# A change to a kernel

A Trainium2 kernel in raw Bass. Each change is traced through the code before it is run; then its result is given, and at the end why.

## The inputs

From the reference program:

~~~python
D_MODEL = 1024
BATCH = 1
SEQ = 512
DEPTH = 1
CHUNK = 64
HEAD_DIM = 64
RWKV_HEADS = 8
D_RWKV = RWKV_HEADS * HEAD_DIM
DECAY_LORA = 64
ICLR_LORA = 64
DECAY_SCALE = 0.606531
GN_EPS = 64e-5
ATT_HEADS = 8
D_ATT = ATT_HEADS * HEAD_DIM
IDX_HEADS = 8
IDX_DIM = 64
TOPK_MAX = 256
Q_BLOCK = 128
NORM_EPS = 1e-6
N_RWKV_COLS = 3 * D_RWKV + DECAY_LORA + ICLR_LORA + D_RWKV
N_DSA_COLS = 3 * D_ATT + D_ATT + IDX_HEADS * IDX_DIM + IDX_DIM + IDX_HEADS
N_MERGE_COLS = 2 * D_MODEL
N_IN = N_RWKV_COLS + N_DSA_COLS + N_MERGE_COLS
RWKV_SPLITS = (D_RWKV, 2 * D_RWKV, 3 * D_RWKV, 3 * D_RWKV + DECAY_LORA,
               3 * D_RWKV + DECAY_LORA + ICLR_LORA)
DSA_SPLITS = (D_ATT, 2 * D_ATT, 3 * D_ATT, 4 * D_ATT,
              4 * D_ATT + IDX_HEADS * IDX_DIM,
              4 * D_ATT + IDX_HEADS * IDX_DIM + IDX_DIM)
_first_inputs = first_inputs
_narrow_inputs = first_inputs
GRID_W = 64
CTX_LEN = 256
D_MIX = D_MODEL
CONV_CH = D_MIX // 2
CONV_WIDTH = 31
def setup_inputs(seed=0):
    out = dict(first_inputs(seed))
    for name, value in second_inputs(seed + 1).items():
        if name != "x":
            out[name + "_2"] = value
    for name, value in third_inputs(seed + 2).items():
        if name != "x":
            out[name + "_3"] = value
    return out
def setup_inputs(seed=0):
    import zlib
    import numpy as np
    out = dict(_drawn_inputs(seed))
    spreads = {}
    factors = {'q_gain': 5.89,
     'k_gain': 7.6,
     'b_mod_2': 2.92,
     'norm_mix_g_2': 8.0,
     'conv_b_2': 7.84,
     'conv_ln_g_2': 8.0,
     'conv_ln_b_2': 8.0,
     'rpb_2': 8.0,
     'norm_ffn_g_2': 6.184}
    for name, (base, spread) in spreads.items():
        noise = np.random.default_rng([zlib.crc32(name.encode()), seed]).standard_normal(out[name].shape)
        drawn = base * np.exp(spread * noise) if base else spread * noise
        out[name] = jnp.asarray(drawn.astype(out[name].dtype))
    for name, factor in factors.items():
        out[name] = (out[name] * factor).astype(out[name].dtype)
    return out
~~~

## The kernel

This version passes the check below. Parts that the changes do not touch are left out, as marked.

~~~python
from contextlib import ExitStack, nullcontext
import numpy as np
import concourse.bass as bass
from concourse import mybir
F32 = mybir.dt.float32
ALU = mybir.AluOpType
ACT = mybir.ActivationFunctionType
AXX = mybir.AxisListType.X
MUL, ADD, SUB, MAX, MIN = ALU.mult, ALU.add, ALU.subtract, ALU.max, ALU.min
P = 128
T = 512
D = 1024
KD = D // P
TB = T // P
L = 256
# ... lines 16 to 92 left out
        self.nc, self.ctx, self.A, self.plan = nc, ctx, arrays, plan
# ... lines 94 to 96 left out
        self.hT = sb("hT", [P, KD, T])
# ... lines 98 to 103 left out
        self.mstage = sb("modulation_rows", [P, 4, P])
# ... lines 105 to 213 left out
def blocks(w, c0, c1):
    kt = w.shape[0] // P
    width = min(SLOT // kt, 512)
    out = []
    for c in range(c0, c1, width):
        n = min(width, c1 - c)
        out.append(([(w[:, c:c + n].rearrange("(k p) c -> p k c", p=P), 0, n)], kt, n))
    return out
# ... lines 222 to 229 left out
def packed(A, i, parts=1):
# ... lines 231 to 246 left out
def activation_sum(ch, n, source=None):
# ... lines 248 to 252 left out
def activation_sums(ch, source=None):
# ... lines 254 to 256 left out
def seven_tiles(ch, tiles, b, natural, dst, before=None, plain_first=False):
# ... lines 258 to 266 left out
    def add(*steps, after_copy=False):
        def part(v, dve, ps, sig):
            if after_copy:
                v.after(by_act, copied)
            for out, x, op in steps:
                got = ps.rearrange("p (m t) -> p m t", m=2)
                v(dve.tensor_tensor(out, x, got, op), sig if out is steps[-1][0] else None)
        return part
# ... lines 275 to 281 left out
def seven_into_stream(ch, tiles, b, n, source, room, gains=None):
# ... lines 283 to 314 left out
def norm_beside_seven(norm, beside, summed=True):
# ... lines 316 to 322 left out
    beside.add(5, scalar=squares(6, norm.square(0), norm.square(1)), vector=None)
    beside.add(6, scalar=squares(7, norm.square(2), norm.square(3)), vector=norm.gather(1))
    beside.add(7, vector=seq(norm.gather(2), norm.gather(3)))
    beside.add(12, scalar=squares(13, norm.square(4), norm.square(5), norm.square_quarter(0)))
    beside.add(12, vector=seq(norm.gather(4), norm.gather(5)))
# ... lines 328 to 337 left out
def project(ch, nblocks, tiles, ahead=None, extra_sync=None, vector_first=None, vector_after=None, scalar_after=None,
            banks=BANKS, tensor_beside={}, vector_beside={}, scalar_beside={}, norm=None, normed_from=0, order=None, split=None,
            joined=None, early=None):
# ... lines 341 to 505 left out
    ch.used = first + nblocks
def weave(main, side):
    out = []
    for i in range(max(len(main), len(side))):
        out += [x[i] for x in (main, side) if i < len(x)]
    return out
# ... lines 512 to 538 left out
def turn_beside_choice(ch, band, i, m):
    dst, bias, first = band
    n = dst.shape[2]
    def part(a, act, ps, sig):
        for g in range(4):
            a(act.activation(dst[:, g, :], ps[:, 32 * g + first:32 * g + first + n], ACT.Identity, bias=bias[:, g:g + 1]),
              sig if g == 3 else None)
    return (None, "X", m, ch.mstage[:, i, :], T, (part, None))
def copy_to(out):
    return (lambda a, act, ps, sig: a(act.copy(out, ps), sig), None)
def act_to(out, func, **kw):
    return (lambda a, act, ps, sig: a(act.activation(out, ps, func, **kw), sig), None)
def inverse_root(a, act, out, src, scale, eps, done):
    a(act.activation(out, src, ACT.Ln, bias=eps, scale=scale))
    a(act.activation(out, out, ACT.Exp, scale=-0.5), done)
# ... lines 554 to 557 left out
class Norm:
    def __init__(self, ch, src, dst, ntok, gain, shift, bank, sq, room, tag="", order=None, banded=False):
        self.order, self.banded = order or list(range(src.shape[1])), banded
        self.ch, self.src, self.dst, self.n, self.gain, self.bias = ch, src, dst, ntok, gain, shift
# ... lines 562 to 578 left out
    def sum(self, pe):
# ... lines 580 to 603 left out
    def warm(self, a, act):
        a(act.activation(self.ch.sm[:, 188:189], self.ch.eps[:, 3:4], ACT.Ln, bias=self.ch.eps[:, 2:3]))
    def root(self, a, act):
        a.after(self.sums, 1)
        inverse_root(a, act, self.rstd, self.bank, 1.0 / (P * self.kt), self.ch.eps[:, 0:1], self.rooted)
    def add_shift(self, a, act):
# ... lines 610 to 615 left out
    def scale(self, v, dve):
# ... lines 617 to 625 left out
class ChainedNorm:
    def __init__(self, ch, gain, gain2, sq, order):
        self.ch, self.order, self.kt, self.sq = ch, order, KD, sq
# ... lines 629 to 632 left out
        self.rows = sq[0:2, 0, :]
# ... lines 634 to 641 left out
    def warm(self, a, act):
# ... lines 643 to 649 left out
    def sum(self, k):
# ... lines 651 to 670 left out
    def root(self, a, act):
# ... lines 672 to 675 left out
    def add_shift(self, a, act):
# ... lines 677 to 693 left out
    def spread(self, pe):
        pe.wait_ge(self.inverted.sem, self.inverted.at(1))
        for room, r in ((self.both_rooms, self.r2), (self.first_room, self.r1)):
            for i in range(4):
                ins = pe.matmul(room[:, i * P:(i + 1) * P], r[:, i:i + 1].to_broadcast([P, P]), self.ch.m("ident"),
                                start=True, stop=True)
            ins.then_inc(self.spread_out.sem, 1)
        self.spread_out.total += 2
    def scale(self, v, dve):
# ... lines 703 to 714 left out
def seq(*parts):
    def run(*engine):
        for part in parts:
            part(*engine)
    return run
# ... lines 720 to 722 left out
    def add(self, where, tensor=None, scalar=None, vector=None):
        place = int(np.floor(where))
        for parts, key, part in ((self.tensor, where, tensor), (self.scalar, place, scalar),
                                 (self.vector, place, vector)):
            if part:
                parts[key] = seq(parts[key], part) if key in parts else part
    def project(self, ch, nblocks, tiles, **options):
        project(ch, nblocks, tiles, tensor_beside=self.tensor, scalar_beside=self.scalar,
                vector_beside=self.vector, **options)
def beside_stream(norm, n0=0):
# ... lines 733 to 745 left out
def block1_start(ch, block):
    nc, A, ps = ch.nc, ch.A, ch.ps
    got_vec, got_masks, got_rest = ch.counters("vectors_loaded", "masks_loaded", "other_masks_loaded")
    got_x = ch.counters("x_loaded0", "x_loaded1")
    blank, zeroed, conditions, squares, gathered, sums, rooted, rows, staged, turned, ready = ch.counters(
        "rows_blank", "conditions_zeroed", "conditions_ready", "norm_squares", "norm_gathered", "norm_sums", "norm_root", "ada_rows",
        "rows_staged", "rows_turned", "h_ready")
    sq, rstd = ch.slot(4, 2), ch.slot(6)[:, 0, :]
    ada = (0, 1, 4, 5)
    for n, b in enumerate(ada):
        ch.free_at[b] = (rows.sem, rows.at(n + 1))
# ... lines 757 to 768 left out
    def modulation(pe, n):
# ... lines 770 to 772 left out
        for k in range(KD):
            if k == KD // 2:
                ch.block_wait(pe, ada[n])
# ... lines 776 to 780 left out
    def turn(pe, n):
        pe.wait_ge(staged.sem, staged.at(n + 1))
        pe.transpose(ps[:, 6 + n % 2, 0:P], ch.mstage[:, n, :], ch.m("ident")).then_inc(turned.sem, 1)
# ... lines 784 to 815 left out
    def _(act):
# ... lines 817 to 828 left out
        for n in range(4):
            a.after(rows, n + 1)
            a(act.copy(ch.mstage[:, n, :], ps[:, 4 + n % 2, 0:P]), staged)
    @block.vector
    def _(dve):
        v = Line(dve, ch.S["vector_step"])
        v(dve.memset(ch.mstage[:, :, :], 0.0), blank)
        v(dve.memset(ch.csil[:, :, :], 0.0))
        for i, e in enumerate((1e-6, 64e-5, 0.0, 1.0, 1e-30)):
# ... lines 838 to 844 left out
        for k in range(4):
            v(dve.tensor_tensor(ch.hT[:, k, :], ch.xT[:, k, :], rstd, MUL))
        for n, first in enumerate(ADA_ORDER):
            if n == 2:
                for k in range(4, KD):
                    v(dve.tensor_tensor(ch.hT[:, k, :], ch.xT[:, k, :], rstd, MUL))
# ... lines 851 to 856 left out
            else:
                for k in range(i, i + 4):
                    v(dve.tensor_scalar(ch.hT[:, k, :], ch.hT[:, k, :], ch.sm[:, 24 + k:25 + k], ch.mod1[:, k:k + 1],
# ... lines 860 to 865 left out
def block1_rwkv_projection(ch):
# ... lines 867 to 869 left out
    for dst, first, b in outs:
        group = []
        for j in range(1 if first == 12 else 4):
            t4 = tmp[:, (sum(map(len, groups)) + j) % 4, :]
            one_mu, mu = ch.sm[:, 32 + first + j:33 + first + j], ch.v("mu", first + j)
            def part_a(a, act, ps, sig, t4=t4, one_mu=one_mu):
                a(act.activation(t4, ps, ACT.Identity, scale=one_mu, bias=ch.eps[:, 2:3]), sig)
# ... lines 877 to 879 left out
            group.append((b, "T", j * P, ch.hT, T, (part_a, part_v)))
        groups.append(group)
    bands = bands2(ch, 0, 5)
    def rows(i, b):
        return (b, "M", 0, None, T, copy_to(ch.mstage[:, i % 4, :]))
    def turned(i, at):
        return turn_rows(ch, bands[i], i, at)
# ... lines 887 to 890 left out
    beside = Beside()
# ... lines 892 to 894 left out
        beside.project(ch, 16, woven, banks=4, ahead=1, extra_sync=load, joined=block, early=early)
def rwkv_prepare(ch, beside, k_at, r_at, g_at):
# ... lines 897 to 900 left out
    before, cum, inverse = ch.slot(8), ch.slot(5), ch.slot(10)
# ... lines 902 to 938 left out
    def sigmoids(first):
        def part(a, act):
            for j in (first, first + 1):
                for i, (out, bias) in enumerate(((before, "w0"), (key, "a0"))):
                    a.after(products, 2 * j + i + 1)
                    a(act.activation(out[:, j, :], ps[:, 4 + 2 * (j - first) + i, :], ACT.Sigmoid, bias=ch.v(bias, j)),
                      lora_out)
        return part
    def key_roots(a, act):
# ... lines 948 to 950 left out
        a(act.activation(kka, kka, ACT.Exp, scale=-0.5), roots)
    def exponents(a, act):
        a.after(cml_ready, 1)
        a(act.activation(inverse, cum, ACT.Exp, scale=-1.0), exps)
# ... lines 955 to 1001 left out
def rwkv_within_chunks(ch):
# ... lines 1003 to 1007 left out
    place = {h: q for q, h in enumerate(order)}
# ... lines 1009 to 1025 left out
    with nullcontext(ch.block) as block:
        @block.tensor
        def _(pe):
# ... lines 1029 to 1031 left out
            def turn_rows():
                i = next(rows_left, None)
                if i is None:
# ... lines 1035 to 1172 left out
def rwkv_chain(ch):
# ... lines 1174 to 1230 left out
    beside = Beside()
    beside.add(-1, seq(key_values(0), write_state(0), key_values(1)), None, update)
    places = [-0.5, -0.25, 0.25, 0.5, 1.0, 1.25, 1.75, 1.75, 2.25, 2.25, 2.75, 2.75, 3]
    for c in range(1, 8):
        beside.add(places[2 * c - 2], read_state(c))
        if c < 7:
            beside.add(places[2 * c - 1], write_state(c) if c == 6 else seq(write_state(c), key_values(c + 1)))
    tiles = [(0, "N", s * P, ch.hT, T, copy_to(v_keys[:, s, :])) for s in range(4)]
    beside.project(ch, 1, tiles, banks=2, ahead=4)
def rwkv_output(ch):
# ... lines 1241 to 1251 left out
    def pair_grams(j):
        def part(pe):
            for i, key in enumerate((bT, kdT)):
# ... lines 1255 to 1267 left out
    def pair_output(j):
        def part(pe):
# ... lines 1270 to 1278 left out
            for s in range(4):
                cols = slice(s * P, (s + 1) * P)
                for i, rows_of in enumerate((u, vN)):
# ... lines 1282 to 1330 left out
    def take_roots(a, act):
        for j in range(4):
            a.after(sums, 5 + j)
            a(act.activation(sq[j], ps[:, B0 + j, :], ACT.Ln, bias=ch.eps[:, 1:2], scale=1.0 / HD))
        for j in range(4):
            a(act.activation(sq[j], sq[j], ACT.Exp, scale=-0.5), roots)
        a(act.activation(gate, gate, ACT.Silu), roots)
    beside = Beside()
# ... lines 1339 to 1343 left out
    beside.add(4, seq(*[mean(j) for j in range(4)]), None, centre)
    beside.add(4.5, None, square)
    beside.add(4.5, seq(*[square_mean(j) for j in range(4)]), take_roots, finish)
    tiles = [(3 * b, "T", j * P, ch.hT, T, copy_to(dst[:, j, :])) for b, dst in ((0, q), (1, k)) for j in range(4)]
    beside.project(ch, 4, tiles, banks=2, ahead=1)
def head_norm(ch, beside, places, tiles, mask, width, bank, sq, rt, eps_col=0):
# ... lines 1350 to 1365 left out
    def root(i):
        def part(a, act):
# ... lines 1368 to 1370 left out
            a(act.activation(rt[:, i % 4, :], ps[:, bank + i % 2, :], ACT.Sqrt, bias=ch.eps[:, eps_col:eps_col + 1],
                             scale=1.0 / width), roots)
        return part
    def scale(i):
# ... lines 1375 to 1381 left out
    for i, n in enumerate(places[:len(tiles)]):
        beside.add(n, total(i), root(i), scale(i))
        if i + 1 < len(tiles):
            beside.add(n, None, square(i + 1))
class Attention:
    def __init__(self, ch, units, scale, bank, width, room, sinks=False):
        self.ch, self.units, self.scale, self.sinks = ch, units, scale, sinks
# ... lines 1389 to 1401 left out
        self.turns = self.N + 5
        self.group, g = [], 0
        for u in units:
            self.group.append(g)
            g += u["close"] is not None
# ... lines 1407 to 1411 left out
    def score(self, pe, i):
        if i < self.N:
            u = self.units[i]
            if i >= 2:
                pe.wait_ge(self.softened.sem, self.softened.at(i - 1))
                if self.units[i - 2]["plain"]:
                    pe.wait_ge(self.plain_scaled.sem, self.plain_scaled.at(i - 1))
            for k, c0 in u["keys"]:
                n = k.shape[-1] if len(k.shape) == 2 else k.shape[-1] * k.shape[-2]
                ins = pe.matmul(self.score_banks(i)[:, c0:c0 + n], u["q"], k, start=True, stop=True)
            ins.then_inc(self.scores.sem, 1)
            self.scores.total += 1
    def tensor(self, i):
        def part(pe):
            if i == 0:
                self.score(pe, 0)
            self.score(pe, i + 1)
# ... lines 1429 to 1438 left out
            if 3 <= i < self.N + 3:
# ... lines 1440 to 1444 left out
                for t, val in enumerate(vs):
# ... lines 1446 to 1450 left out
    def vector(self, i):
        def part(v, dve):
            if i < self.N:
# ... lines 1454 to 1460 left out
                for n, (b, c0, w) in enumerate(u["biases"]):
                    v(dve.scalar_tensor_tensor(s[:, c0:c0 + w], both[:, c0:c0 + w], self.sign * self.scale, b, MUL,
# ... lines 1463 to 1479 left out
            if i >= 5 and self.units[i - 5]["close"] is not None:
# ... lines 1481 to 1483 left out
    def scale_plain(self, a, act, i):
        if i < self.N and self.units[i]["plain"]:
# ... lines 1486 to 1488 left out
            for c0, w in self.units[i]["plain"]:
                a(act.mul(self.S[i % 3][:, c0:c0 + w], self.score_banks(i)[:, c0:c0 + w],
                          self.sign * self.scale), self.plain_scaled)
    def scalar(self, i):
        def part(a, act):
# ... lines 1494 to 1501 left out
            if i < self.N:
# ... lines 1503 to 1506 left out
                a(act.activation(s, s, ACT.Exp, bias=stat[:, 1:2], scale=self.sign, accum_out=stat[:, 2:3]), self.expd)
            self.scale_plain(a, act, i + 1)
        return part
    def spread(self, beside, places, first=0):
        for n, i in enumerate(range(first, self.turns)):
            beside.add(places[min(n, len(places) - 1)], self.tensor(i), self.scalar(i), self.vector(i))
class PairAttention:
    def __init__(self, ch, pairs, scale, bank, rooms, cols, lag=2, between={}, sets=1):
        self.ch, self.pairs, self.scale, self.bank, self.sets = ch, pairs, scale, bank, sets
# ... lines 1516 to 1525 left out
        self.turns = self.N + lag + 3
        self.group, g = [], 0
        for u in pairs:
            self.group.append(g)
            g += u["close"] is not None
# ... lines 1531 to 1534 left out
    def score(self, pe, i):
        if i < self.N:
            u = self.pairs[i]
            if i >= self.sets:
                pe.wait_ge(self.softened.sem, self.softened.at(2 * (i + 1 - self.sets)))
            for c0, k0, n in u["keys"]:
                for a in range(2):
                    ins = pe.matmul(self.scored(i, a)[:, c0:c0 + n], u["q"][a], u["k"][a][:, k0:k0 + n], start=True,
                                    stop=True)
            ins.then_inc(self.scores.sem, 1)
            self.scores.total += 1
# ... lines 1546 to 1567 left out
                                    stop=t == n - 1)
            if part == parts - 1:
                ins.then_inc(self.summed.sem, 1)
                self.summed.total += 1
    def tensor(self, i):
# ... lines 1573 to 1580 stand in the diff
            self.values(pe, j - 1, 0, parts)
            self.turn(pe, j, 1)
            if parts == 2:
                self.values(pe, j - 1, 1, parts)
        return part
    def vector(self, i):
        def part(v, dve):
            if i < self.N:
# ... lines 1589 to 1592 left out
                for a in range(2):
# ... lines 1594 to 1597 left out
                    v(dve.tensor_tensor_reduce(S, got, b, -self.scale, 3e38, ADD, MIN, self.st[:, 2 * (i % 3) + a, 1:2]),
# ... lines 1599 to 1609 left out
            if c >= 0 and self.pairs[c]["close"] is not None:
# ... lines 1611 to 1613 left out
    def scalar(self, i, between=None):
        def part(line, act):
            for a in range(2):
# ... lines 1617 to 1622 left out
                    line(act.copy(self.pT[2 * (j % 2) + a][:, 0:n], self.turned_to(a)[:, 0:n]), self.copied)
                if i < self.N:
                    x, stat = self.S[2 * (i % self.depth) + a][:, 0:self.pairs[i]["cols"]], self.st[:, 2 * (i % 3) + a, :]
                    line.after(self.softened, 2 * i + a + 1)
                    line(act.activation(x, x, ACT.Exp, bias=stat[:, 1:2], scale=-1.0, accum_out=stat[:, 2:3]), self.expd)
# ... lines 1628 to 1634 stand in the diff
            beside.add(max(np.ceil(where) - 1, -1) if i < len(places) else where, vector=self.vector(i))
def halves(n0, n1):
    return [n + h for n in range(n0, n1) for h in (-0.5, 0)]
def dsa_projection(ch):
    iq, ik = ch.slot(5), ch.slot(6)
# ... lines 1640 to 1654 left out
    tiles = [(0, "T", j * P, ch.hT, T, copy_to(iq[:, j, :])) for j in range(4)]
    keyed = (keys_and_weights, None)
    tiles += [(1, "T", 0, ch.hT, T, keyed)]
    tiles, n = modulated(ch, tiles, 2, bands2(ch, 5, 10))
    beside = Beside()
    weights_at = next(i for i, t in enumerate(tiles) if t[5] == keyed)
# ... lines 1661 to 1664 left out
    beside.project(ch, n, tiles, banks=6)
def dsa_scores(ch):
    ps = ch.ps
    iq, ik, score = ch.slot(5), ch.slot(6), ch.slot(8)
# ... lines 1669 to 1672 left out
    def tensor(pe):
        for i, (s, h) in enumerate(units):
# ... lines 1675 to 1680 left out
    def scalar(a, act):
        for i, (s, h) in enumerate(units):
# ... lines 1683 to 1686 left out
            a(act.activation(rel[:, i % 4, 0:n], ps[:, 4 + i % 4, 0:n], ACT.Relu, scale=HD ** -0.5), relus)
    def row(s):
        def part(v, dve):
            for h in range(8):
# ... lines 1691 to 1694 left out
                if h == 0:
                    v(dve.tensor_scalar(score[:, s, 0:n], rel[:, i % 4, 0:n], w, None, MUL), added)
                else:
                    v(dve.scalar_tensor_tensor(score[:, s, 0:n], rel[:, i % 4, 0:n], w, score[:, s, 0:n], MUL, ADD),
                      added)
        return part
    return tensor, scalar, seq(*[row(s) for s in range(1, 4)])
def dsa_select(ch):
    score, bias = ch.slot(8), ch.slot(7)
    best = ch.sm[:, 152:160]
    def run(v, dve):
        v(dve.tensor_copy(bias[:, 0, 0:P], ch.m("adm")))
        for s in range(1, 4):
            n = P * (s + 1)
            row = score[:, s, 0:n]
# ... lines 1710 to 1715 left out
def dsa_attention(ch, tiles):
    q, k, v, gate, bias, out = (ch.slot(9), ch.slot(10), ch.slot(4), ch.slot(3), ch.slot(7), ch.slot(11))
    pairs, both = [], (slice(0, 64), slice(64, 128))
    for j in range(4):
        for s in range(4):
            n = P * (s + 1)
            def close(line, dve, ps, sig, j=j):
                line(dve.tensor_tensor(out[:, j, :], ps, gate[:, j, :], MUL), sig)
            pairs.append(dict(
                q=[q[rows, j, s * P:(s + 1) * P] for rows in both], k=[k[rows, j, 0:n] for rows in both], keys=[(0, 0, n)],
                bias=[bias[:, s, 0:n]] * 2, biased=n, cols=n,
                v=[[v[:, t, (2 * j + a) * HD:(2 * j + a + 1) * HD] for t in range(s + 1)] for a in range(2)],
# ... lines 1728 to 1734 stand in the diff
    block1_rwkv_projection(ch)
    rwkv_within_chunks(ch)
    rwkv_chain(ch)
    rwkv_output(ch)
    dsa_projection(ch)
# ... lines 1740 to 1750 stand in the diff
    tiles = []
    for b in range(2):
        for j in range(4):
            def part(v, dve, ps, sig, n=4 * b + j):
                v(dve.tensor_tensor(merged[:, n, :], ps, ga[:, n, :], MUL), sig)
            tiles.append((b, "T", j * P, y, T, (None, part)))
# ... lines 1757 to 1759 left out
    tiles, beside, opened = [], Beside(), ch.counter("f_sigmoids")
    ch.counter("h_sums")
    beside.add(-1, vector=seq(weight_sum(ch, own - 4, 0), weight_sum(ch, own - 4, 1), activation_sum(ch, 0), activation_sum(ch, 1),
                              weight_sum(ch, own - 4, 2), activation_sum(ch, 2), weight_sum(ch, own - 4, 3), activation_sum(ch, 3)))
    for b in range(2):
        dst = quarters(gb[:, 4 * b:4 * b + 4, :])
        seven_tiles(ch, tiles, b, False, dst, plain_first=b == 0)
        for n, quarter in ([(1, 0), (4, 3), (5, 1), (6, 2)] if b == 0 else quarters_done(b)):
            beside.add(7 * b + n, scalar=silu_quarter(ch, dst[quarter], 6 * b + n, ACT.Sigmoid, opened))
    tiles = [t[0:3] + (ch.hT,) + t[4:] for t in tiles]
# ... lines 1770 to 1778 left out
            tiles.append((2 + b, "T", j * P, yb, T, (None, part)))
    beside.project(ch, 4, tiles)
    tiles = []
# ... lines 1782 to 1784 left out
    norm = Norm(ch, ch.xT, ch.hT, T, [ch.sm[:, 24 + i:25 + i] for i in range(8)],
                [ch.mod2[:, i, 0:1] for i in range(8)], 7, ch.slot(0), ch.slot(10), order=STREAM_DONE, banded=True)
    context = Norm(ch, ctxT, hcT, L, [ch.sm[:, 32 + i:33 + i] for i in range(8)],
                   [ch.mod2[:, i, 1:2] for i in range(8)], 6, ch.slot(3), ch.slot(4), "context_")
    aux = ch.counter("aux_loaded")
    beside = Beside()
# ... lines 1791 to 1795 left out
    def context_squares(a, act):
        a.after(aux, 16)
        seq(*[context.square(k) for k in range(8)])(a, act)
    context_gathers = seq(*[context.gather(k) for k in range(1, 7)])
    beside.add(-1, vector=seq(activation_sums(ch, merged), block2_gains(ch)))
    for n in range(4):
# ... lines 1802 to 1808 stand in the diff
    w, m = A["w_in"], blocks(A["w_mod_2"], 0, 6144)
    ada = [packed(A, i, 2) for i in (0, 1, 4, 5)] + [blocks(A["w_ada"], c, c + 512)[0] for c in (2048, 2560)]
    lora, k, r = [packed(A, i) for i in (2, 3, 6)]
    v, g = [blocks(w, c0, c1)[0] for c0, c1 in ((1024, 1536), (1664, 2176))]
# ... lines 1813 to 1819 stand in the diff
    def part(v, dve):
        for o, j, c, g in ((24, 8, 0, "norm_mix_g_2"), (32, 8, 1, "norm_mix_g_2"), (40, 32, 0, "norm_ffn_g_2")):
            v(dve.scalar_tensor_tensor(ch.sm[:, o:o + 8], ch.mod2[:, j:j + 8, c], 1.0, ch.v(g, 0, 8), ADD, MUL))
    return part
def conv_taps(ch, vpad, y, j):
    def run(v, dve):
# ... lines 1826 to 1834 left out
def conv_norm(ch, y, sq, room, bank):
    ps = ch.ps
    mean, rstd = room[:, 0, :], room[:, 1, :]
    sums, centred, squares, root, made = ch.counters("cn_sums", "cn_centred", "cn_squares", "cn_root", "cn_made")
# ... lines 1839 to 1856 left out
    def scale(v, dve):
        v.after(root, 1)
# ... lines 1859 to 1864 left out
    def take_root(a, act):
        a.after(sums, 2)
        inverse_root(a, act, rstd, ps[:, bank, :], 1.0 / 512, ch.eps[:, 0:1], root)
    def finish(a, act):
        for j in range(4):
            a.after(centred, 5 + j)
            a(act.activation(y[:, j, :], sq[:, j, :], ACT.Silu, bias=ch.v("conv_ln_b_2", j),
                             scale=ch.v("conv_ln_g_2", j)), made)
    return (total, square_total), (square, take_root, finish), (centre, scale)
# ... lines 1874 to 1889 left out
def neighbourhood_attention(ch, block, finish_convolution):
# ... lines 1891 to 1894 left out
    def load(sp):
        softened = att.softened
# ... lines 1897 to 1903 left out
    for j in range(4):
        def close(line, dve, ps, sig, j=j):
            line(dve.tensor_copy(by_token(out[:, j, :]), by_band(ps)), sig)
        for s, (group, near) in enumerate(((0, v[0:2]), (1, shifted[0:2]), (3, shifted[1:3]), (4, v[2:4]))):
# ... lines 1908 to 1917 left out
    ch.free_at[block] = (multiplied.sem, multiplied.at(2))
# ... lines 1919 to 1930 left out
            a(act.copy(v[4 + s], ch.ps[:, 7 - s, :]), there)
        return part
    def context_there(pe):
        pe.wait_ge(there.sem, there.at(2))
    between = {i: context_products(i // 2, i % 2) for i in range(4)}
    between[4] = context_there
# ... lines 1937 to 1942 stand in the diff
            beside.add(-1, scalar=context_copy(i - 1))
    beside.project(ch, 0, [], extra_sync=load)
def value_tiles(ch):
    v = ch.slot(3, 2)
    return ([v[:, t, :] for t in range(6)],
            [v[:, 6, :], v[:, 7, :], ch.slot(1, 2).rearrange("p a t -> p (a t)")[:, 3072:3584]])
def block2_mixer(ch, norm):
# ... lines 1950 to 1963 left out
    tiles = [(0, "T", j * P, hcT, L, copy_to(k[:, j, T:T + L])) for j in range(4)]
# ... lines 1965 to 1967 left out
    for j in range(4):
        tiles.append((1, "T", j * P, ch.hT, T, copy_to(a_[:, j, :])))
        def part_a(a, act, ps, sig, j=j):
            a(act.activation(sig_g[:, j, :], ps, ACT.Sigmoid), sig)
        def part_v(v_, dve, ps, sig, j=j):
            v_(dve.tensor_tensor(by_token(vpad[:, j, 15:15 + T]), by_band(a_[:, j, :]), by_band(sig_g[:, j, :]), MUL), sig)
        tiles.append((2, "T", j * P, ch.hT, T, (part_a, part_v)))
    tiles += [(0, "T", j * P, ch.hT, T, copy_to(k[:, j, 0:T])) for j in range(4)]
    tiles += [(3, "T", j * P, ch.hT, T, copy_to(q[:, j, :])) for j in range(4)]
# ... lines 1977 to 1984 left out
    tiles += [(4, "N", s * P, ch.hT, T, (take_values(s), None)) for s in range(4)]
    (total, square_total), (square, take_root, finish), (centre, scale) = conv_norm(ch, y, ch.slot(5), ch.slot(6), 7)
    vector_beside = {5 + 2 * j: conv_taps(ch, vpad, y, j) for j in range(4)}
    project(ch, 5, tiles, banks=7, vector_first=clear_ends,
            vector_after=seq(clear_context_bias(ch, norm), scale_table(ch, 0), scale_table(ch, 1), centre, scale), norm=norm,
# ... lines 1990 to 1992 left out
    both, tiles, out = ch.slot(7, 2), [], ch.used
    for b in range(2):
        seven_into_stream(ch, tiles, b, 4 * b, both, ch.slot(3)[:, b, :], [ch.mod2[:, 16 + n, 0:1] for n in range(8)])
    norm = Norm(ch, ch.xT, None, T, None, None, 7, ch.slot(4), ch.slot(5), order=STREAM_DONE)
# ... lines 1997 to 2015 left out
    beside = Beside()
    norm_beside_seven(norm, beside, summed=False)
    first_sums = [activation_sum(ch, n, both) for n in (0, 1)] + [weight_sum(ch, out, n) for n in (0, 1)]
    last_sums = [x for n in (2, 3) for x in (activation_sum(ch, n, both), weight_sum(ch, out, n))]
    beside.add(-1, scalar=warm_root, vector=seq(*first_sums, *last_sums))
# ... lines 2021 to 2024 left out
    beside.add(5, vector=seq(weigh, gain_pairs))
    with nullcontext(ch.block) as block:
        beside.project(ch, 2, tiles, banks=6, ahead=RING + 1, extra_sync=load)
        ch.keep_parts(ch.ring[:, 3, :], [ch.spare[:, 0:2048], ch.spare[:, 2048:4096]])
        rows = route(ch, norm, block, len(tiles))
        return experts(ch, block, *rows)
def router_views(ch):
    row = ch.mstage[:, :, :].rearrange("p a c -> p (a c)")
# ... lines 2033 to 2035 left out
def affinity_views(ch):
    row = ch.mstage[:, :, :].rearrange("p a c -> p (a c)")
# ... lines 2038 to 2040 left out
def route(ch, norm, block, ntiles):
# ... lines 2042 to 2047 left out
    logit, root = ch.slot(4)[:, 3, :], norm.rstd[0:2, :]
# ... lines 2049 to 2054 left out
    (quarter_logits, quarters_taken, logits, roots, roots_turned, inverted, turned, copied, softmax_steps, expd, aff_turned,
     spread, taken, chosen, chosen_turned, marked, counted) = ch.counters(
# ... lines 2057 to 2066 left out
    def _(pe):
# ... lines 2068 to 2093 left out
        for s in range(4):
            ins = pe.transpose(ps[:, 0, 2 * s:2 * s + 2], root[:, s * P:(s + 1) * P], ch.m("ident")[0:2, 0:2])
# ... lines 2096 to 2106 left out
        ins.then_inc(spread.sem, 1)
# ... lines 2108 to 2121 left out
        for sig, n in ((quarter_logits, 1), (turned, 8), (logits, 1), (roots_turned, 1), (aff_turned, 1), (spread, 1),
# ... lines 2123 to 2125 left out
    def _(act):
        a = Line(act, ch.S["scalar_step"])
        def copy_rows(n):
            a.after(turned, n + 1)
            a(act.activation(hN[:, n // 2, (n % 2) * 512:(n % 2 + 1) * 512], ps[:, 2 + n % 3, :], ACT.Identity,
                             scale=rstd[:, n // 2:n // 2 + 1], bias=ch.eps[:, 2:3]), copied)
        a.after(norm.sums, 1)
        a(act.activation(root, norm.bank[0:2, :], ACT.Sqrt, bias=ch.eps[0:2, 0:1], scale=1.0 / D), roots)
# ... lines 2134 to 2140 left out
        a.after(spread, 1)
# ... lines 2142 to 2171 left out
def experts(ch, block, rows_there, gains_there):
# ... lines 2173 to 2175 left out
    oh = ch.mstage[:, 2:4, :].rearrange("p a c -> p (a c)").rearrange("p (s c) -> p s c", c=CAP)
# ... lines 2177 to 2181 left out
    rows = ch.slot(4)[:, 1, :]
# ... lines 2183 to 2187 left out
    norm = ChainedNorm(ch, ch.v("norm_final_g_2", 0, 8), ch.v("norm_g_even_3", 0, 8), ch.slot(0), LAST_ORDER)
# ... lines 2189 to 2205 left out
    def halves(e):
        return ((0, slice(0, 256)), (7, slice(256, 512))) if e == 0 else ((0, slice(0, 512)),)
# ... lines 2208 to 2211 left out
    def _(pe):
        def gather(e):
# ... lines 2214 to 2219 left out
            for bank, c in halves(e):
# ... lines 2221 to 2226 left out
        def turn_gathered(e):
            for i, (bank, c) in enumerate(halves(e)):
# ... lines 2229 to 2345 left out
        norm.sum(0)(pe)
# ... lines 2347 to 2349 left out
    def _(act):
        a = Line(act, ch.S["scalar_step"])
        def take_gathered(e):
            for i, (bank, c) in enumerate(halves(e)):
# ... lines 2354 to 2373 left out
        norm.warm(a, act)
# ... lines 2375 to 2379 left out
    def _(dve):
# ... lines 2381 to 2391 left out
        def modulated_rows(e):
            for i, (bank, c) in enumerate(halves(e)):
# ... lines 2394 to 2405 left out
        def add(e, some=range(8)):
            for i in some:
                n = (LAST_ORDER if e == E_ - 1 else scatter_order)[i]
                v.after(scattered, 8 * e + i + 1)
                v(dve.scalar_tensor_tensor(ch.xT[:, n, :], ps[:, scatter_banks(e, i // 2)[i % 2], :],
                                           ch.mod2[:, 40 + n, 0:1], ch.xT[:, n, :], MUL, ADD), added)
# ... lines 2412 to 2440 left out
    ch.used = first + 12 * E_
# ... lines 2442 to 2444 left out
def block2_mixer_plan(A):
    w = blocks(A["w_in_2"], 0, 2560)
    return [w[3], w[0], w[1], w[2], w[4]] + blocks(A["w_out_2"], 0, D)
def block2_plan(A):
    out = block2_mixer_plan(A)
    for e in range(E_):
# ... lines 2451 to 2454 left out
        for i in range(4):
# ... lines 2456 to 2458 left out
            else:
                rows = [A["w_down_2"][e, j * 512:(j + 1) * 512, i // 2 * 512:(i // 2 + 1) * 512] for j in (i % 2 * 2, i % 2 * 2 + 1)]
                out.append(([(w.rearrange("(p t) c -> p t c", t=4), 4 * j, 512) for j, w in enumerate(rows)], 8, 512))
    return out
def even_gating(ch, beside, n0):
# ... lines 2464 to 2471 left out
    loaded, var_ready, root, normed, mixed, gated = ch.counters(
# ... lines 2473 to 2483 left out
    def layer_norm(s):
        def part(line, dve):
            if s == 0:
                line.after(root, 1)
# ... lines 2488 to 2493 left out
    def deviation(a, act):
        a.after(var_ready, 1)
        a(act.activation(mv[:, :, 1], mv[:, :, 1], ACT.Sqrt, bias=ch.eps[:, 0:1]), root)
# ... lines 2497 to 2523 left out
    beside.add(1, scalar=deviation)
# ... lines 2525 to 2527 left out
def window_attention(ch):
    q, kv, gate = ch.slot(9, 2), ch.slot(11), ch.slot(2, 2)
    k, v = kv[:, 0:2, :], kv[:, 2:4, :].rearrange("p a t -> p (a t)").rearrange("p (s c) -> p s c", c=256)
    band = ch.slot(7).rearrange("p a t -> p (a t)")
    dist, mask = band[:, 0:384], band[:, 384:768]
    bias = [band[:, 768 + i * 384:768 + (i + 1) * 384] for i in range(2)]
    loaded = ch.counter("bias_loaded")
    def load(sp):
        sp.dma_start(band[:, 0:768], ch.A["band"]).then_inc(loaded.sem, 16)
# ... lines 2537 to 2556 left out
    tiles = [(b, "T", j * P, ch.hT, T, act_to(gate[:, 4 * b + j, :], ACT.Silu)) for b in range(2) for j in range(4)]
# ... lines 2558 to 2561 left out
    beside = Beside()
    att = Attention(ch, units, P ** -0.5, bank=3, width=1, room=ch.slot(4, 2), sinks=True)
    att.spread(beside, halves(0, 2) + [2, 2.5, 3] + sorted(halves(4, 8) + [4, 6] + [*range(8, 22)] + [8.5, 11.5, 14.5, 17.5, 19.5]))
    for n in range(4):
        beside.add(n, vector=activation_sum(ch, n, a_out))
# ... lines 2567 to 2569 left out
    beside.project(ch, 4, tiles, banks=3, extra_sync=load)
def share_tiles(ch, source, per, nblocks):
    tiles = []
# ... lines 2573 to 2576 left out
            tiles.append((b, "T", j * P, source, T, (None, part)))
    return tiles
def add_to_stream(ch, source, per, nblocks, norm, vector={}, scalar_first=nothing, **options):
    tensor, scalar, gathers = beside_stream(norm)
    tensor[-1] = options.pop("tensor_first", nothing)
    scalar[-1] = seq(scalar_first, norm.warm)
    project(ch, nblocks, share_tiles(ch, source, per, nblocks), banks=7, tensor_beside=tensor, scalar_beside=scalar,
            vector_beside=both(vector, gathers), **options)
# ... lines 2585 to 2587 left out
def silu_quarter(ch, x, done, function=ACT.Silu, sig=None):
# ... lines 2589 to 2593 left out
def even_start(ch, norm, raw, raws, block):
# ... lines 2595 to 2598 left out
    tiles = []
    first = ch.used
    beside = Beside()
# ... lines 2602 to 2616 left out
        tiles.append((0, "T", j * P, raw, T, (None, part)))
# ... lines 2618 to 2620 left out
    beside.add(-1 + 4 / KD, seq(norm.sum(1), norm.sum(2)))
    beside.add(-1 + 5 / KD, norm.sum(3))
    beside.add(-1 + 6 / KD, seq(norm.sum(4), norm.sum(5)))
    beside.add(-1 + 7 / KD, seq(norm.sum(6), norm.sum(7)))
    beside.add(2 / KD, norm.turn)
    beside.add(7 / KD, norm.spread)
# ... lines 2627 to 2632 left out
    for i, (dst, natural) in enumerate(dsts):
        b, n0 = i + 1, 4 + 7 * i
        seven_tiles(ch, tiles, b, natural, quarters(dst, natural), plain_first=b == 1)
# ... lines 2636 to 2642 left out
    beside.project(ch, 6, tiles, banks=6, norm=norm, normed_from=4, order=[2, 4, 3, 5, 0, 1], joined=block)
    return norm
def even_layer(ch):
    u = ch.slot(0, 2)
    tiles = []
    q, kv = ch.slot(9, 2), ch.slot(11)
    vb = kv[:, 2:4, :].rearrange("p a t -> p (a t)").rearrange("p (s c) -> p s c", c=256)
    tiles = []
    for b in range(2):
        seven_tiles(ch, tiles, b, False, quarters(q[:, 4 * b:4 * b + 4, :]))
    tiles += [(2, "T", j * P, ch.hT, T, copy_to(kv[:, j, :])) for j in range(2)]
    tiles += [(2, ("N", 256, 512), s * P, ch.hT, T, copy_to(vb[:, s, :])) for s in range(4)]
    beside = Beside()
# ... lines 2656 to 2658 left out
    beside.project(ch, 3, tiles, banks=4, extra_sync=load)
    window_attention(ch)
    bounds, gates = odd_bounds(ch)
    heads, first, tiles = ch.slot(2, 2), ch.used, []
# ... lines 2663 to 2665 left out
    norm = Norm(ch, ch.xT, ch.hT, T, [ch.v("norm_g_odd_3", i) for i in range(8)], None, 7, ch.slot(9), ch.slot(0),
                order=STREAM_DONE)
    beside = Beside()
    norm_beside_seven(norm, beside)
    beside.add(-1, scalar=seq(gates, norm.warm), vector=seq(activation_sums(ch, heads), bounds))
# ... lines 2671 to 2673 left out
    beside.project(ch, 2, tiles, banks=7)
    return norm
def odd_bounds(ch):
    differences = ch.counter("bounds_differences")
    def subtract(v, dve):
        for i, n in enumerate(("hgrn_gamma_fwd_3", "hgrn_gamma_bwd_3")):
            v(dve.tensor_tensor(ch.sm[:, 16 * i:16 * i + 16], ch.v(n, 16, 16), ch.v(n, 0, 16), SUB), differences)
    def gate(a, act):
        a.after(differences, 2)
        a(act.activation(ch.sm[:, 32:64], ch.sm[:, 0:32], ACT.Sigmoid, scale=-1.0))
        a(act.activation(ch.sm[:, 0:32], ch.sm[:, 0:32], ACT.Sigmoid))
# ... lines 2685 to 2692 left out
def head_scaled(ch, v, dve, h, done):
    root = head_roots(ch)[1][:, 4 * h:4 * h + 4].unsqueeze(2).to_broadcast([P, 4, P])
    out, got = (x.rearrange("p (s v) -> p s v", v=P) for x in (ch.slot(8)[:, h, :], ch.ps[:, 3 + h % 2, :]))
    v(dve.tensor_tensor(out, got, root, MUL), done)
def odd_tail(ch, G):
# ... lines 2698 to 2705 left out
    def root(a, act):
        inverse_root(a, act, roots, sums, 1.0 / P, ch.eps[:, 0:1], rooted)
    def scale(h):
# ... lines 2709 to 2733 left out
def odd_group(ch, G, norm, block):
# ... lines 2735 to 2758 left out
    tiles = []
    seven_tiles(ch, tiles, 0, False, quarters(F), plain_first=not G)
# ... lines 2761 to 2767 left out
    def gates(d, quarter, done):
# ... lines 2769 to 2889 left out
    def root(h):
# ... lines 2891 to 2946 left out
    beside = Beside()
# ... lines 2948 to 2971 left out
        beside.add(where, scalar=part)
    for i in range(7):
        beside.add(chain[i], vector=step(i))
# ... lines 2975 to 2982 left out
        beside.add(where, vector=part)
# ... lines 2984 to 2994 left out
def odd_layer(ch, norm):
    for G in range(4):
        odd_group(ch, G, norm if G == 0 else None, ch.block if G else None)
    roots, scale, turn, gate, heads = odd_tail(ch, 3)
# ... lines 2999 to 3003 left out
    norm = even_layer(ch)
# ... lines 3005 to 3019 left out
        ch = Chip(nc, ctx, A, plan(A))
# ... lines 3021 to 3029 left out
    rows = out.rearrange("(k p) t -> p k t", p=P)
# ... lines 3031 to 3075 left out
    rows = [np.broadcast_to(np.asarray(inputs[n]).reshape(1, -1), (P, np.asarray(inputs[n]).size))
            for n in ("gmlp_ln_g_3", "gmlp_ln_b_3", "gmlp_b_s_3")]
# ... lines 3078 to 3082 left out
def kernel(**inputs):
# ... lines 3084 to 3087 left out
    A = {n: nc.dram_tensor("in_" + n, a.shape, F32, kind="ExternalInput").ap() for n, a in arrays.items()}
# ... lines 3089 to 3092 left out
~~~

## The check

Each version is built for the chip and then run in the instruction-level simulator with its race detector on. The run must end, and the outputs must be finite and agree with the reference within bounds. A version can fail by a data race, a semaphore race, a deadlock, NaN or inf, wrong values, a read of memory that it has not written, or a refusal by the build. The simulator fills memory that was never written with NaN and refuses most reads of bytes that still belong to an earlier tile.

## Change 1, to the kernel above

~~~diff
--- before.py
+++ after.py
@@ -1573,8 +1573,6 @@
         j = i - self.lag
         parts = 2 if self.lag > 2 and i + 1 >= self.N else 1
         def part(pe):
-            if i == 0:
-                self.score(pe, 0)
             self.between.get(i, nothing)(pe)
             self.score(pe, i + 1)
             self.turn(pe, j, 0)
@@ -1628,7 +1626,10 @@
             if between:
                 between(line, act)
         return part
-    def spread(self, beside, places):
+    def first_score(self, pe):
+        self.score(pe, 0)
+    def spread(self, beside, places, opening=None):
+        beside.add(places[0] if opening is None else opening, self.first_score)
         for i in range(self.turns):
             where = places[min(i, len(places) - 1)]
             beside.add(where, self.tensor(i), self.scalar(i))
@@ -1728,7 +1729,7 @@
                 col=s * P, close=close if s == 3 else None))
     beside = Beside()
     att = PairAttention(ch, pairs, HD ** -0.5, 3, [ch.slot(0, 2).rearrange("p k t -> p (k t)"), ch.spare[:, :]], T)
-    att.spread(beside, [-1] * 2 + halves(0, 8))
+    att.spread(beside, [-0.25, 0.25, 0.5, 0.75, 1, 1.25] + halves(2, 8), opening=-1)
     beside.project(ch, 2, tiles, banks=3)
 def block1(ch):
     A = ch.A
@@ -1740,11 +1741,12 @@
     score_tensor, score_scalar, score_vector = dsa_scores(ch)
     gate, ga = ch.slot(3), ch.slot(5, 2)
     gates = [(0, "T", j * P, ch.hT, T, act_to(gate[:, j, :], ACT.Silu)) for j in range(4)]
-    tiles = [(2 * i + 1, "T", j * P, ch.hT, T, act_to(ga[:, 4 * i + j, :], ACT.Sigmoid)) for i in range(2) for j in range(4)]
+    tiles = [(b, "T", j * P, ch.hT, T, act_to(ga[:, 4 * i + j, :], ACT.Sigmoid)) for i, b in enumerate((1, 4)) for j in range(4)]
     bands = gate_bands(ch) + bands2(ch, 10, 12)
-    rows = [(b, "M", 0, None, T, copy_to(ch.mstage[:, i, :])) for i, b in enumerate((2, 4, 5, 6))]
-    tiles = gates + tiles[0:4] + rows[0:1] + tiles[4:8] + rows[1:4]
-    tiles += [turn_beside_choice(ch, band, i, m) for i, (band, m) in enumerate(zip(bands, (8, 13, 14, 15)))]
+    rows = [(b, "M", 0, None, T, copy_to(ch.mstage[:, i, :])) for i, b in enumerate((2, 3, 5, 6))]
+    turns = [turn_beside_choice(ch, band, i, m) for i, (band, m) in enumerate(zip(bands, (8, 9, 13, 15)))]
+    tiles = (gates + tiles[0:4] + rows[0:2] + turns[0:1] + tiles[4:5] + turns[1:2] + rows[2:3] + tiles[5:6] + rows[3:4]
+             + turns[2:3] + tiles[6:7] + turns[3:4] + tiles[7:8])
     project(ch, 7, tiles, banks=4, tensor_beside={-1: score_tensor}, scalar_beside={-1: score_scalar},
             vector_beside={-1: score_vector}, vector_after=dsa_select(ch))
     merged, gb, y, yb, tmp = ga, ch.slot(0, 2), ch.slot(2), ch.slot(11), ch.slot(9)
@@ -1802,7 +1804,8 @@
         beside.add(1 + n, vector=weight_sum(ch, own + 1, n))
     beside.add(2, scalar=context_squares)
     beside.add(3, vector=context_gathers)
-    beside.add(4, context.sum, seq(context.root, context.add_shift, norm.warm), context.scale)
+    beside.add(5, context.sum)
+    beside.add(4, None, seq(context.root, context.add_shift, norm.warm), context.scale)
     beside.project(ch, 2, tiles, banks=6, extra_sync=load)
     return norm
 def block1_plan(A):
@@ -1813,7 +1816,7 @@
     return ([ada[0], ada[1], lora, k, ada[2], ada[3], r, m[0], m[1], v, m[2], g, m[3], m[4], None, None]
             + blocks(w, 3200, 3712) + blocks(w, 2176, 2688) + [None, None] + blocks(w, 2688, 3200)
             + weave(blocks(w, 4224, 4736) + joined(w, [(4736, 4808)]), m[5:10]) + blocks(w, 3712, 4224)
-            + weave(blocks(w, 4808, 5832), ada[4:6]) + m[10:12] + blocks(A["w_a_out"], 0, 1024)
+            + blocks(w, 4808, 5320) + ada[4:6] + blocks(w, 5320, 5832) + m[10:12] + blocks(A["w_a_out"], 0, 1024)
             + blocks(w, 5832, 6856) + blocks(A["w_b_out"], 0, 1024)
             + blocks(A["w_o"], 0, 1024))
 def block2_gains(ch):
@@ -1937,6 +1940,7 @@
     att = PairAttention(ch, pairs, HD ** -0.5, 0, [ch.hT[:, :, :].rearrange("p k t -> p (k t)"), ch.spare[:, :]], T,
                         lag=3, between=between, sets=2)
     beside = Beside()
+    beside.add(-1, att.first_score)
     for i in range(att.turns):
         beside.add(-1, att.tensor(i), att.scalar(i, finish_convolution if i == 0 else None), att.vector(i))
         if 1 <= i < 3:
~~~

### Trace

1. The diff, hunk by hunk.
 - `PairAttention.tensor`: `self.score(pe, 0)` leaves turn 0.
 - `first_score` and `spread(..., opening=None)`: score 0 becomes its own tensor part. It touches `scores` and the score banks.
 - `dsa_attention`: places become `[-0.25, 0.25, 0.5, 0.75, 1, 1.25] + halves(2, 8)`, opening at -1.
 - `block1`, seven-block projection: `ga` blocks (1,3) become (1,4); row blocks (2,4,5,6) become (2,3,5,6); turns are interleaved, with `m` values (8,9,13,15).
 - Norm at the end of `block1`: `context.sum` moves on TensorE from key 4 to key 5. The scalar and vector parts stay at 4.
 - `block1_plan`: the weave becomes `w[4808:5320]`, `ada[4:6]`, `w[5320:5832]`.
 - `neighbourhood_attention`: adds `beside.add(-1, att.first_score)`.

2. Plan against tiles. The old weave gave block 1 = w, 2 = ada[4], 3 = w, 4 = ada[5], 5 and 6 = m[10:12]. The new list gives 1 = w, 2 = ada[4], 3 = ada[5], 4 = w, 5 and 6 = m[10:12]. Block 0 is `blocks(w, 3712, 4224)`. The tiles use `enumerate((1, 4))` for `ga` and (2,3,5,6) for rows. Each name meets its weights, and 7 blocks remain. `blocks(w, 4808, 5320)` is 512 columns with kt = 8, the same width as the first half of the old 1024-column call. The later plan entries keep their indices.

3. Is each `m` still the tile that makes the row? Old order: gates 0-3, `ga` 4-7, row 8, `ga` 9-12, rows 13-15, turns 16-19. Old `m` was (8,13,14,15), which are exactly the row tile indices. New order: gates 0-3, `ga` 4-7, rows 8 and 9, turn 10, `ga` 11, turn 12, row 13, `ga` 14, row 15, turn 16, `ga` 17, turn 18, `ga` 19. Rows sit at 8, 9, 13, 15, as the new tuple says. Turns 10, 12, 16, 18 all follow their rows. The total is 20 in both. Each row i writes `mstage[:, i, :]`, a different quarter, so row 2 at tile 13 cannot overwrite what turn 1 reads.

4. Could an interleaved turn deadlock TensorE and ScalarE? Turn 10 needs the copy of tile 8. ScalarE empties tiles in order, and tiles 8 and 9 are already issued. With four banks, tile 10 takes bank 2, last used by tile 6. Turn 12 takes bank 0 and needs tile 9 copied; turn 16 needs tile 13; turn 18 needs tile 15. Every wait points backwards.

5. Does the ring release block 4 too soon? Last uses are now: block 0 at 3, 1 at 7, 2 at 8, 3 at 9, 5 at 13, 6 at 15, 4 at 19. Blocks no longer finish in numeric order, so one shared completion count would free block 4's slot at tile 13. The printed bookkeeping is per block: `ch.free_at[b] = (rows.sem, rows.at(n + 1))` and `ch.free_at[block] = (multiplied.sem, multiplied.at(2))`. The lines in `project` that fill it are left out. What is printed is a pair for each block, which permits out-of-order finishing. Blocks 5 and 6 are needed while 4 is live; 4, 5 and 6 together want three slots, and `ch.ring[:, 3, :]` shows at least four. With four, block 5 waits for block 1 and block 6 for block 2, both finished by tile 8. No cycle.

6. Does `ga` = slots 5 and 6 hit `iq`/`ik`? Those are read by `score_tensor` at -1. ScalarE's relus at -1 consume the scores, and the first `ga` write is tile 4, later in the same strict FIFO queue. Unaffected by the reordering.

7. Attention places. Old list: -1, -1, -0.5, 0, 0.5, 1, then 1.5 onward. `halves(2, 8)` = 1.5, 2, ..., 7, twelve entries, so the new list also has 18 and turns 6 to 20 are unchanged. Vector places, `max(ceil(where)-1, -1)`: turn 0 gives -1; turns 1 to 4 (0.25, 0.5, 0.75, 1) give 0; turn 5 gives 1; turns 6 and 7 give 1. They are monotone.

8. Waits, first trips. `score(pe, 0)` at key -1 increments `scores`. Vector(0) at -1 softens unit 0. Tensor(0) at -0.25 calls `score(1)`, which waits for `softened.at(2)`, met by vector(0). Tensor(1) at 0.25 waits for 4, from vector(1) at place 0, behind the evacuation of tile 0, whose issue on TensorE is already complete. Tensor(2) at 0.5 waits for 6, tensor(3) at 0.75 for 8, tensor(4) at 1 for 10, all from vectors at place 0. Vector(4) itself needs score 4, issued by tensor(3) at 0.75. TensorE needs the evacuation of tile 1 only at tile 4 (three banks), beyond key 1. A middle trip, turn 7 at 2, and the last trips at 7 are as before.

9. Are quarter keys looked up? A dropped part would hang everything behind `softened`. The tiles multiply `y` with four k steps, so -0.25 is -1 + 3/4, 0.25 is 1/4 and 0.75 is 3/4. The lookup is left out, but this same kind of tile already takes half keys, `rwkv_chain` uses -0.25 and 1.75, and `even_start` uses `-1 + 7 / KD`. Each new value is an exact binary fraction on a k boundary. Nothing printed drops it.

10. `first_score` before turn 0. In the neighbourhood version both have key -1, and `seq(parts[key], part)` runs score 0, then `between`, then score 1: the old sequence. For the dsa version score 0 opens at -1, before tile 0. `self.scores.total` is still raised once per unit. Score banks start at 3 while projection uses 0 to 2. No other `PairAttention` construction is printed.

11. `context.sum` at 5 against its readers at 4. ScalarE's `context.root` waits for sums, VectorE's `context.scale` for the root. TensorE must reach key 5, after tile 5. With `banks=6`, tiles 0 to 5 use banks 0 to 5 and need no evacuation of tile 4; tile 6 needs only tile 0's. Inputs to the sum are the gathers at vector place 3 and the squares at scalar place 2, already before place 4. Does block 1 need weight sums held up behind `context.scale`? They are added at places 1 to 4 before the context part, so the one at 4 precedes it in `seq`, and block 1 starts at tile 7. Norm bank 7 and context bank 6 are outside 0 to 5. The circle is not closed.

12. Weighing. No wait points forward into its own waiter, and the block numbers and `m` values agree with the new order. The riskiest access is the reload of block 4's ring slot while tiles 14, 17 and 19 still read it; the per-block `ch.free_at[b]` pairs close it as far as is printed. The forecast is a pass, with residual risk in the unseen `project` body.

Verdict before the run: it passes the check (chance of passing: 82 in 100).

### Result

The version passed the check. It also gave the right result on a Trainium2 chip.

## Why change 1 passed

A near version deadlocked:

~~~text
DeadlockException: Deadlock detected!
simulate(): machine quiescent with 13 timeline(s) still parked — deadlock:
  Core 0: ACT waits for DVE, DVE waits for PE, PE waits for ACT.
  Core 0: ACT is stuck at I-7770 (Activation, kernel.py:1625): scores_scaled (Sem172) is 62 and must be >= 63. DVE I-21117 (ISA, kernel.py:1596) would add 1, but comes 2 instructions after I-8057, where DVE is stuck; 33 more instructions would add to it.
  Core 0: DVE is stuck at I-8057 (EventSemaphore, just before kernel.py:1596): scores (Sem171) is 31 and must be >= 32. PE I-14132 (Matmult, kernel.py:1421) would add 1, but comes 3071 instructions after I-7492, where PE is stuck; 32 more instructions would 
~~~

From that version to this one:

~~~diff
--- before.py
+++ after.py
@@ -1941,4 +1941,5 @@
                         lag=3, between=between, sets=2)
     beside = Beside()
+    beside.add(-1, att.first_score)
     for i in range(att.turns):
         beside.add(-1, att.tensor(i), att.scalar(i, finish_convolution if i == 0 else None), att.vector(i))
~~~

The change removes `if i == 0: self.score(pe, 0)` from `PairAttention.tensor`, so each user must now issue unit 0's score. `dsa_attention` does it through `spread(..., opening=-1)`. `neighbourhood_attention` builds its own loop without `spread`, and `beside.add(-1, att.first_score)` before that loop is what keeps it right. `seq(parts[key], part)` places it before turn 0's `between` and `self.score(pe, i + 1)`, the old order.

The near version differs only by lacking that line. Its units loop over four `j` and four `s`, 16 pairs, like the 16 of `dsa_attention`. Without score 0, this attention adds 15, so `scores` stops at 16 + 15 = 31. DVE at I-8057 needs 32, the wait for the last unit. ACT at I-7770 needs 63 with 62 present: 32 + 2 * 15 + 1, the last unit's first half. PE waits for ACT at I-7492, likely in a later turn. The next instruction that would add to `scores` stands 3071 instructions behind it, so the ring closes.

The rule comes from the code and the message: a counted wait needs its increment issued before the waiter's own dependants. That unit 0 was softened from banks that held no score of its own is likely, not shown by the message; the later units still had their own scores issued.

The trace in hindsight. The forecast was right. Step 10 decided it: it found both parts at key -1 and the old sequence restored. Step 12 ranked the reload of block 4's ring slot as riskiest; the near version shows the missing score in `neighbourhood_attention` to be a real break point. Steps 5, 9 and 11 rested on left-out lines of `project`: the ring release, the lookup of quarter keys and the bank reuse. So did step 8's claim that tile 0's issue "is already complete". The simulator pass and the correct chip result settle these doubts for this version.

To carry over. When a first step is moved out of a shared method into a helper, list every caller, including loops that bypass the helper, and count that each still makes as many increments as its waits expect.
